# Two macaron transformer layers with gated FFN, gMLP and attention

A Trainium2 kernel in raw Bass, and a series of changes to it. Each change is traced through the code, then its result is given.

The kernel keeps a residual `h` in SBUF and runs six sub-blocks listed in `SUBS`, each with a pre-norm, a projection chain and a post-norm whose result is added back to `h`. Weights and activations of the projections and of attention are split into float32r high and low parts: act makes the high part (dve for `p_hi`, pool for `vp_hi`), dve or pool the low part, and the PE accumulates three product passes. The sync engine streams weight units through two `raw` slots, counted by `raw_loaded`, `hi_ready`, `lo_ready` and `w_used`. Between sub-blocks, `boundary` on act and dve handles two token halves A and B, with pool sharing the sums and residual adds. Every order across engines is an explicit semaphore wait, and many counts grow by a fixed amount per sub-block.

## The inputs

The reference program's inputs, by name, type and shape:

~~~text
x: float32 [1, 512, 1024]
norm_pre: float32 [2, 3, 1024]
norm_post: float32 [2, 3, 1024]
ffn_w_gate: float32 [2, 2, 1024, 2816]
ffn_w_up: float32 [2, 2, 1024, 2816]
ffn_w_down: float32 [2, 2, 2816, 1024]
a_w_in: float32 [1, 1024, 2048]
a_ln_g: float32 [1, 1024]
a_w_s: float32 [1, 8, 128, 128]
a_b_s: float32 [1, 8, 128]
a_w_out: float32 [1, 1024, 1024]
b_w_qkv: float32 [1, 1024, 3072]
b_w_o: float32 [1, 1024, 1024]
~~~

## The kernel

This version passes the check below. Parts that the changes do not touch are left out, as marked.

~~~python
from contextlib import ExitStack
import concourse.bass as bass
from concourse import mybir
from concourse.alu_op_type import AluOpType as ALU
ACT = mybir.ActivationFunctionType
F32 = mybir.dt.float32
F32R = mybir.dt.float32r
BF16 = mybir.dt.bfloat16
P = 128
DM = 1024
KC = DM // P
T = 512
TT = T // P
DFF = 2816
NF = DFF // P
UNIT = 1024
G = 8
RMS_EPS = 1e-6
LN_EPS = 1e-5
HD = 64
HEAD_PAIRS = 8
QSCALE = HD ** -0.5
MASKED = -1e30
BQ = [0, 128, 256, 256]
BOFF = [0, 512, 896, 1152]
BPOS = [(0, 0), (1, 128), (2, 0), (2, 256)]
AW = 1408
PIECES = [(0, 512, 0, 512), (640, 1536, 512, 1408)]
SUBS = [("ffn", 0, 0), ("gmlp", 0, 0), ("ffn", 0, 1), ("ffn", 1, 0), ("attn", 0, 0), ("ffn", 1, 1)]
PAIRS = {"ffn": NF + NF // 2, "gmlp": 12, "attn": 16}
BASE = [sum(PAIRS[k] for k, _, _ in SUBS[:s]) for s in range(len(SUBS) + 1)]
NPAIR = BASE[-1]
NSUB = len(SUBS)
EARLY = 4
LAG = 3
HALF = [slice(0, T // 2), slice(T // 2, T)]
A, B = 0, 1
def build(nc, x, norm_pre, norm_post, w_gate, w_up, w_down, a_w_in, a_ln_g, a_w_s, a_b_s, a_w_out,
          b_w_qkv, b_w_o, out):
    ctx = ExitStack()
    with ctx:
        cursor = [(nc.sbuf_base + 31) // 32 * 32]
        def place(name, shape, dt=F32, at=None):
            n = (4 if dt != BF16 else 2)
            for d in shape[1:]:
                n *= d
            if at is None:
                at = cursor[0]
                cursor[0] += (n + 31) // 32 * 32
            return nc.alloc_sbuf_tensor_at(name, shape, dt, offset=at), at + n
        def sb(name, shape, dt=F32):
            return place(name, shape, dt)[0]
# ... lines 53 to 70 left out
        NG = 12 * KC + KC
# ... lines 72 to 86 left out
        u, a1 = place("u", [P, KC, T], at=after_m)
        v, a1 = place("v", [P, TT, DM], at=a1)
        y_hi, a1 = place("y_hi", [P, KC, T], F32R, at=a1)
        y_lo, a1 = place("y_lo", [P, KC, T], F32R, at=a1)
        wsT, a1 = place("wsT", [P, G, P], at=a1)
        bias_bc, a1 = place("bias_bc", [P, G, P], at=a1)
        vst, a1 = place("vst", [P, 40], at=a1)
        ws_raw, _ = place("ws_raw", [P, G, P], at=region)
        ut, a1 = place("ut", [P, 2, T], at=region + 4096)
        yt, a1 = place("yt", [P, 2, T], at=a1)
        vsq, _ = place("vsq", [P, DM], at=a1)
        e_t, a1 = place("e_t", [P, 2, AW], at=region)
        p_hi, a1 = place("p_hi", [P, 2, AW], F32R, at=a1)
        p_lo, a1 = place("p_lo", [P, 2, AW], F32R, at=a1)
        assert a1 >= after_sq
        o_hi, a1 = place("o_hi", [P, KC, T], F32R, at=a1)
        o_lo, a1 = place("o_lo", [P, KC, T], F32R, at=a1)
        vt, a1 = place("vt", [P, TT, DM], at=a1)
        qk_hi, a1 = place("qk_hi", [P, 2, 2, T], F32R, at=a1)
        qk_lo, a1 = place("qk_lo", [P, 2, 2, T], F32R, at=a1)
        qy, _ = place("qy", [P, 2, T], at=a1)
# ... lines 108 to 115 left out
        psum = ctx.enter_context(nc.psum_tensor("psum", [P, 8 * T], F32))
        bank = [psum[:, i * T:(i + 1) * T] for i in range(8)]
        def sem(name):
            return ctx.enter_context(nc.semaphore(name))
        def halves(name):
            return [sem(name + "_a"), sem(name + "_b")]
# ... lines 122 to 188 left out
        splo_ready = sem("splo_ready")
        loga_ready = sem("loga_ready")
        a_ready = sem("a_ready")
        ahi_ready = sem("ahi_ready")
        alo_ready = sem("alo_ready")
        o_ready = sem("o_ready")
        ohi_ready = sem("ohi_ready")
        olo_ready = sem("olo_ready")
        out_turned = sem("out_turned")
        out_by_act = sem("out_by_act")
        out_by_dve = sem("out_by_dve")
        stored = sem("stored")
        def own_adds(s):
            return 2 if s < NSUB - 1 else 4
        def gain(pre, s, d):
            _, layer, j = SUBS[s]
            j = {"ffn": 2 * j, "gmlp": 1, "attn": 1}[SUBS[s][0]]
            at = (0 if pre else 6 * KC) + (layer if SUBS[s][0] != "attn" else 1) * 3 * KC + j * KC + d
            return gcol[:, at:at + 1]
        def ffn_index(s):
            return sum(k == "ffn" for k, _, _ in SUBS[:s])
# ... lines 210 to 223 left out
        COLS = [slice(0, TT // 2), slice(TT // 2, TT)]
        RBANK = [3, 4]
        XBANK = [(4, 5, 6, 7), (2, 3, 4, 5)]
        HB = [0, 6]
        TURN = [5, 6, 7, 0, 1, 2, 3, 4]
# ... lines 229 to 231 left out
        def _(sp):
            sp.dma_start(g_rows[0:48, :], norm_pre.rearrange("l j (c p) -> (l j c) p", p=P)).then_inc(g_loaded, 16)
            sp.dma_start(g_rows[48:96, :], norm_post.rearrange("l j (c p) -> (l j c) p", p=P)).then_inc(g_loaded, 16)
            sp.dma_start(g_rows[96:104, :], a_ln_g.rearrange("l (c p) -> (l c) p", p=P)).then_inc(g_loaded, 16)
            def load_x(half):
                for tt in (2 * half, 2 * half + 1):
                    sp.dma_start(x_in[:, tt, :], x[0, tt * P:(tt + 1) * P, :]).then_inc(x_loaded[half], 16)
            load_x(A)
            def load(n, par, src, view):
                if not (isinstance(n, int) and n < 2):
                    sp.wait_ge(lo_ready, n - 1)
                sp.dma_start(view(raw[:, par, :]), src).then_inc(raw_loaded[par], 16)
            def by_k(dst):
                return dst.rearrange("p (k f) -> p k f", k=KC)
            def by_half(dst):
                return dst.rearrange("p (k f) -> p k f", k=2)
            def flat(dst):
                return dst
            for s, (kind, layer, j) in enumerate(SUBS):
# ... lines 251 to 270 left out
                def load_v(n, c):
                    for q in range(4):
                        load(n + q, q % 2, w[:, 2 * q:2 * q + 2, v0 + c * T:v0 + (c + 1) * T], by_half)
                if kind == "gmlp":
# ... lines 275 to 277 left out
                    for e in range(2):
                        load(n0 + 6 + e, e, w[:, :, (2 + e) * P:(3 + e) * P], by_k)
                    sp.wait_ge(w_used, n0 + 2)
                    sp.wait_ge(rbc_ready, s + 1)
                    sp.dma_start(ws_raw[:, :, :], a_w_s[0].rearrange("g t s -> t g s")).then_inc(gm_loaded, 16)
                    sp.dma_start(bias_bc[:, :, :].rearrange("p g t -> p (g t)"),
                                 a_b_s[0].rearrange("g t -> (g t)").partition_broadcast(P)).then_inc(gm_loaded, 16)
# ... lines 285 to 288 left out
                else:
# ... lines 290 to 298 left out
                    w_o = b_w_o[0].rearrange("(k p) n -> p k n", p=P)
                    with sp.Fori(0, KC // 2) as i:
                        for c in range(2):
                            load(n0 + 24 + 2 * i + c, c, w_o[:, :, bass.ds((2 * i + c) * P, P)], by_k)
                    continue
                with sp.Fori(0, KC // 2) as i:
                    for c in range(2):
                        load(n1 + 2 * i + c, c, a_w_out[0, bass.ds((2 * i + c) * P, P), :], flat)
            for tt in range(TT):
                sp.wait_ge(out_by_act, (2, 4, 5, 6)[tt])
                if tt >= TT // 2:
                    sp.wait_ge(out_by_dve, tt - 1)
                sp.dma_start(out[0, tt * P:(tt + 1) * P, :], o_tok[:, tt, :]).then_inc(stored, 16)
            sp.wait_ge(stored, 16 * TT)
        @block.gpsimd
        def _(pool):
            pool.memset(ident[:, :], 0.0).then_inc(const_ready, 1)
            pool.memset(ones[:, :], 1.0).then_inc(const_ready, 1)
            pool.memset(eps_col[:, 0:1], RMS_EPS).then_inc(const_ready, 1)
            pool.memset(eps_col[:, 1:2], LN_EPS).then_inc(const_ready, 1)
            pool.memset(tri_f[:, 0, :], -1.0).then_inc(const_ready, 1)
# ... lines 320 to 328 left out
            def pre_sums(s):
                pool.wait_ge(hsq_ready, 8 * s + 3)
                pool.tensor_tensor(sqa[:, :], m[:, 0, :], m[:, 2, :], ALU.add).then_inc(hsum_even, 1)
                for i, d in enumerate((4, 6)):
                    pool.wait_ge(hsq_ready, 8 * s + d + 1)
                    pool.wait_ge(hsum_even, 3 * s + i + 1)
                    pool.tensor_tensor(sqa[:, :], sqa[:, :], m[:, d, :], ALU.add).then_inc(hsum_even, 1)
            def post(s):
                for half in (A, B):
                    hs = HALF[half]
                    for i, d in enumerate(range(1, 5)):
                        pool.wait_ge(msq_ready[half], 8 * s + d + 1)
                        if d > 1:
                            pool.wait_ge(msum_ready[half], 4 * s + i)
                        pool.tensor_tensor(sqa[:, hs], sqa[:, hs] if d > 1 else sq[:, 0, hs], sq[:, d, hs],
                                           ALU.add).then_inc(msum_ready[half], 1)
                for half in (A, B):
                    hs = HALF[half]
                    for d in range(own_adds(s), KC):
                        pool.wait_ge(applied[half], 8 * s + d + 1)
                        pool.tensor_tensor(h[:, d, hs], h[:, d, hs], m[:, d, hs], ALU.add).then_inc(h_ready[half], 1)
            for s, (kind, _, _) in enumerate(SUBS):
                pre_sums(s)
# ... lines 352 to 355 left out
                if kind == "attn":
                    b = BASE[s]
                    def split_unit(pair, par, c):
                        pool.wait_ge(hi_ready, 2 * pair + c + 1)
                        pool.wait_ge(lo_ready, 2 * pair + c)
                        pool.tensor_tensor(w_lo[:, 2 * par + c, :], raw[:, c, :], w_hi[:, 2 * par + c, :].bitcast(F32),
                                           ALU.subtract).then_inc(lo_ready, 1)
                    def stage_v(p):
                        pool.tensor_copy(diag[:, :, :], vt[:, :, bass.ds(p * P, P)]).then_inc(vp_copied, 1)
                        pool.wait_ge(vp_copied, p + 1)
                        pool.tensor_tensor(vp_hi[:, :, :], diag[:, :, :],
                                           ones[:, :].rearrange("p (a n) -> p a n", a=1).broadcast_to([P, TT, P]),
                                           ALU.mult).then_inc(vp_ready, 1)
                        pool.wait_ge(vp_ready, 2 * p + 1)
                        pool.tensor_tensor(vp_lo[:, :, :], diag[:, :, :], vp_hi[:, :, :].bitcast(F32),
                                           ALU.subtract).then_inc(vp_ready, 1)
                    def head_pair(p, par):
                        for e in range(2):
                            split_unit(p + (b + 8), (b + par) % 2, e)
                        pool.wait_ge(o_ready, 2 * p + 2)
                        stage_v(p + 1)
# ... lines 377 to 385 left out
        def _(act):
            def split(pair, par):
                for c in range(2):
                    split_unit(pair, par, c)
            def split_unit(pair, par, c):
                act.wait_ge(raw_loaded[c], 16 * pair + 16)
                if not (isinstance(pair, int) and pair < 2):
                    act.wait_ge(w_used, 2 * pair + (c - 3))
                act.activation(w_hi[:, 2 * par + c, :], raw[:, c, :], ACT.Copy).then_inc(hi_ready, 1)
            def pre_hi(s, d, half):
                act.wait_ge(h_ready[half], 8 * s + d + 1)
                act.activation(xn_hi[:, d, HALF[half]], h[:, d, HALF[half]], ACT.Copy,
                               scale=gain(True, s, d)).then_inc(xhi_ready[half], 1)
            def pre_squares(s):
                for d in range(KC):
                    act.activation(m[:, d, :], h[:, d, :], ACT.Square).then_inc(hsq_ready, 1)
            def pre_root(s):
                act.wait_ge(htotal_ready, s + 1)
                act.activation(std[:, :], bank[2][:, 0:TT], ACT.Sqrt, bias=eps_col[:, 0:1],
                               scale=1.0 / DM).then_inc(std_ready, 1)
            def out_square(s, d, half):
                src = m[:, d, HALF[half]]
                if half == A:
                    act.wait_ge(m_evac[A], 8 * s + d + 1)
                elif SUBS[s][0] == "attn" and d < KC - 2:
                    act.wait_ge(m_evac[B], d + 1)
                else:
                    src = bank[d][:, HALF[B]]
                act.activation(sq[:, d, HALF[half]], src, ACT.Square).then_inc(msq_ready[half], 1)
            def out_b(s, d):
                wait_out(act, s, d, B)
                act.activation(m[:, d, HALF[B]], bank[d][:, HALF[B]], ACT.Copy)
                out_square(s, d, B)
            def out_root(s, half):
                cols = COLS[half]
                if SUBS[s][0] == "ffn":
                    act.wait_ge(mmean_ready[half], ffn_index(s) + 1)
                    act.activation(m_root[:, cols], m_mean[:, cols], ACT.Sqrt, scale=4.0).then_inc(mroot_ready[half], 1)
                else:
                    act.wait_ge(mtotal_ready[half], s + 1)
                    act.activation(m_root[:, cols], bank[2][:, cols], ACT.Sqrt, bias=eps_col[:, 0:1],
                                   scale=1.0 / DM).then_inc(mroot_ready[half], 1)
            def post(s):
                act.preload_act_table(ACT.Sqrt)
                for d in range(KC - 2 if SUBS[s][0] == "attn" else 0, KC):
                    out_square(s, d, A)
            def boundary(s):
                last = s == NSUB
                t = s - 1
                first = KC - 2 if SUBS[t][0] == "attn" else 0
                def hi(d, half):
                    if not last:
                        pre_hi(s, d, half)
                for d in range(first, 3):
                    out_b(t, d)
                out_root(t, A)
                for d in range(max(first, 3), 5):
                    out_b(t, d)
                for i in range(3):
                    hi(i, A)
                    if i + 5 >= first:
                        out_b(t, i + 5)
                for d in range(3, 6):
                    hi(d, A)
                out_root(t, B)
                for d in range(6, KC):
                    hi(d, A)
                if last:
                    return
                b = BASE[s]
                for d in range(KC):
                    hi(d, B)
                    if d == 1:
                        split_unit(b + 1, (b + 1) % 2, 0)
                split_unit(b + 1, (b + 1) % 2, 1)
            def start():
                for d in range(KC):
                    pre_hi(0, d, A)
                split(0, 0)
                for j in range(KC // 2):
                    act.wait_ge(x_turned[B], j + 1)
                    act.activation(h[:, 2 * j:2 * j + 2, HALF[B]],
                                   bank[XBANK[B][j]][:, :].rearrange("p (c t) -> p c t", c=2),
                                   ACT.Copy).then_inc(h_ready[B], 2)
                for d in range(KC):
                    pre_hi(0, d, B)
                split(1, 1)
            def pre_norm(s):
                pre_squares(s)
                split(BASE[s] + 2, BASE[s] % 2)
                pre_root(s)
            act.wait_ge(gains_ready, 1)
            for s, (kind, _, _) in enumerate(SUBS):
# ... lines 479 to 484 left out
                if kind == "ffn":
                    q0 = NF * ffn_index(s)
                    def hidden(f, c, pair):
# ... lines 488 to 493 left out
                        act.wait_ge(y_ready, q0 + f + 1)
                        act.activation(hid_hi[:, bass.ds(f, 1), :], yf[:, c:c + 1, :], ACT.Copy).then_inc(hid_hi_ready, 1)
                    hidden(0, 0, None)
                    hidden(1, 1, b + 3)
# ... lines 498 to 506 left out
                if kind == "gmlp":
                    def v_gelu(c):
                        act.wait_ge(w_used, 2 * b + (6 if c == 0 else 12))
                        act.wait_ge(rstd_ready, s + 1)
                        for tt in range(TT):
                            act.activation(v[:, tt, c * T:(c + 1) * T], bank[4 + tt][:, :], ACT.Gelu,
                                           scale=rstd[:, tt:tt + 1],
                                           accum_out=vst[:, 4 * c + tt:4 * c + tt + 1]).then_inc(v_ready, 1)
                    def u_gelu(i):
                        for c in range(2):
                            act.wait_ge(ut_ready, 2 * i + c + 1)
                            act.activation(u[:, 2 * i + c, :], ut[:, c, :], ACT.Gelu).then_inc(u_ready, 1)
# ... lines 519 to 534 left out
                    act.activation(vst[:, 20:24], vst[:, 16:20], ACT.Sqrt, bias=eps_col[:, 1:2],
                                   scale=1.0 / DM).then_inc(ln_std, 1)
                    act.preload_act_table(ACT.Gelu)
                    act.wait_ge(ws_turned, 1)
                    for q in range(2):
                        act.activation(wsT[:, 4 * q:4 * q + 4, :], bank[4 + q][:, :].rearrange("p (g t) -> p g t", g=4),
                                       ACT.Copy).then_inc(ws_ready, 1)
                    def y_high(g):
                        act.wait_ge(ym_ready, g + 1)
                        act.activation(y_hi[:, g, :], yt[:, g % 2, :], ACT.Copy).then_inc(yhi_ready, 1)
                    u_gelu(2)
                    split(b + 8, b % 2)
                    y_high(0)
                    y_high(1)
                    u_gelu(3)
                    split(b + 9, (b + 9) % 2)
                    for g in range(2, G):
                        y_high(g)
                    split(b + 10, b % 2)
                    split(b + 11, (b + 11) % 2)
                    split(b + 12, b % 2)
                if kind == "attn":
                    def v_out(c):
                        act.wait_ge(w_used, 2 * b + (6 if c == 0 else 12))
                        act.wait_ge(rstd_ready, s + 1)
                        for tt in range(TT):
                            act.activation(vt[:, tt, c * T:(c + 1) * T], bank[4 + tt][:, :], ACT.Copy,
                                           scale=rstd[:, tt:tt + 1]).then_inc(v_ready, 1)
                    def qk_high(p, par, c):
                        act.wait_ge(qy_ready, 2 * p + c + 1)
                        act.activation(qk_hi[:, par, c, :], qy[:, c, :], ACT.Copy,
                                       scale=QSCALE if c == 0 else 1.0).then_inc(qk_hi_ready, 1)
# ... lines 567 to 574 left out
                    def keep_ln(n, e):
                        act.wait_ge(e_step, 4 * n + 3)
                        act.activation(e_t[:, e, :], e_t[:, e, :], ACT.Ln, bias=ones[:, 0:1]).then_inc(e_step, 1)
                    def weights(n, e):
                        act.wait_ge(loga_ready, n + 1)
                        for p0, p1, s0, s1 in PIECES:
                            act.activation(e_t[:, e, s0:s1], psum[:, Z0[e] + p0:Z0[e] + p1], ACT.Exp).then_inc(a_ready, 1)
                    def head_out(n, p, e):
                        act.wait_ge(o_ready, n + 1)
                        rows = slice(HD * e, HD * e + HD)
                        act.activation(o_hi[rows, bass.ds(p, 1), :], bank[6][rows, :].rearrange("p (a n) -> p a n", a=1),
                                       ACT.Copy).then_inc(ohi_ready, 1)
                    def head_pair(p, par, more, last=False):
                        for e in range(2):
# ... lines 589 to 619 left out
                    def squares(d):
                        for half in (A, B):
                            out_square(s, d, half)
                    split(b + 14, b % 2)
                    squares(0)
                    squares(1)
                    split(b + 15, (b + 15) % 2)
                    for d in range(2, 5):
                        squares(d)
                    split_unit(b + 16, b % 2, 0)
                    squares(5)
                    split_unit(b + 16, b % 2, 1)
                post(s)
            boundary(NSUB)
            for q in (0, 1, 2, 3, 5, 7):
                act.wait_ge(out_turned, q + 1)
                act.activation(o_tok[:, q // 2, (q % 2) * T:(q % 2 + 1) * T], bank[TURN[q]][:, :],
                               ACT.Copy).then_inc(out_by_act, 1)
        @block.vector
        def _(dve):
            def split_unit(pair, par, c):
                dve.wait_ge(hi_ready, 2 * pair + c + 1)
                dve.tensor_tensor(w_lo[:, 2 * par + c, :], raw[:, c, :], w_hi[:, 2 * par + c, :].bitcast(F32),
                                  ALU.subtract).then_inc(lo_ready, 1)
            def split(pair, par):
                split_unit(pair, par, 0)
                split_unit(pair, par, 1)
            def pre_lo(s, d, half):
                hs = HALF[half]
                dve.wait_ge(xhi_ready[half], 8 * s + d + 1)
                dve.scalar_tensor_tensor(out=xn_lo[:, d, hs], in0=h[:, d, hs], scalar=gain(True, s, d),
                                         in1=xn_hi[:, d, hs].bitcast(F32), op0=ALU.mult,
                                         op1=ALU.subtract).then_inc(xlo_ready[half], 1)
            def diagonals(inv, tiles):
                for tt in tiles:
                    last = dve.tensor_scalar(diag[:, tt, :], ident[:, :], inv[:, tt:tt + 1], None, ALU.mult)
                return last
            def pre_norm(s):
# ... lines 658 to 669 left out
                if SUBS[s][0] == "ffn":
                    dve.scalar_tensor_tensor(out=e2[:, :], in0=std[:, :], scalar=RMS_EPS, in1=std[:, :],
                                             op0=ALU.mult, op1=ALU.mult).then_inc(e2_ready, 1)
                dve.wait_ge(hbc_ready, s + 1)
                dve.tensor_copy(rbc[:, :], bank[3][:, :]).then_inc(rbc_ready, 1)
# ... lines 675 to 682 left out
            def post(s):
                for d in range(KC - 2 if SUBS[s][0] == "attn" else 0, KC):
                    out_evac(s, d, A)
            def out_mean(s, half):
                if SUBS[s][0] == "ffn":
                    cols = COLS[half]
                    dve.wait_ge(mtotal_ready[half], s + 1)
                    dve.wait_ge(e2_ready, ffn_index(s) + 1)
                    dve.scalar_tensor_tensor(out=m_mean[:, cols], in0=bank[2][:, cols], scalar=1.0 / DM, in1=e2[:, cols],
                                             op0=ALU.mult, op1=ALU.add).then_inc(mmean_ready[half], 1)
            def out_inverse(s, half):
                dve.wait_ge(mroot_ready[half], s + 1)
                dve.reciprocal(m_inv[:, COLS[half]], m_root[:, COLS[half]]).then_inc(minv_ready[half], 1)
                dve.wait_ge(minv_ready[half], s + 1)
                diagonals(m_inv, (2 * half, 2 * half + 1)).then_inc(mdiag_ready[half], 1)
            def step(s, d, half):
                hs = HALF[half]
                dve.scalar_tensor_tensor(out=m[:, d, hs], in0=m[:, d, hs], scalar=gain(False, s, d),
                                         in1=bank[RBANK[half]][:, hs], op0=ALU.mult,
                                         op1=ALU.mult).then_inc(applied[half], 1)
                if d < own_adds(s):
                    dve.wait_ge(applied[half], 8 * s + d + 1)
                    dve.tensor_tensor(h[:, d, hs], h[:, d, hs], m[:, d, hs], ALU.add).then_inc(h_ready[half], 1)
            def boundary(s):
                last = s == NSUB
                t = s - 1
                def lo(d, half):
                    if not last:
                        pre_lo(s, d, half)
                out_mean(t, A)
                out_inverse(t, A)
                dve.wait_ge(mbc_ready[A], t + 1)
                for d in range(KC):
                    step(t, d, A)
                    if d >= LAG:
                        lo(d - LAG, A)
                out_mean(t, B)
                lo(5, A)
                out_inverse(t, B)
                lo(6, A)
                dve.wait_ge(mbc_ready[B], t + 1)
                step(t, 0, B)
                lo(7, A)
                step(t, 1, B)
                for d in range(2, KC):
                    step(t, d, B)
                    if d >= LAG:
                        lo(d - LAG, B)
                if last:
                    return
                b = BASE[s]
                split_unit(b + 1, (b + 1) % 2, 0)
                for d in range(KC - LAG, KC):
                    lo(d, B)
                split_unit(b + 1, (b + 1) % 2, 1)
            def start():
                for j in range(KC // 2):
                    dve.wait_ge(x_turned[A], j + 1)
                    dve.tensor_copy(h[:, 2 * j:2 * j + 2, HALF[A]],
                                    bank[XBANK[A][j]][:, :].rearrange("p (c t) -> p c t", c=2)).then_inc(h_ready[A], 2)
                dve.wait_ge(gains_ready, 1)
                for d in range(4):
                    pre_lo(0, d, A)
                split(0, 0)
                for d in range(4, KC):
                    pre_lo(0, d, A)
                for d in range(KC):
                    pre_lo(0, d, B)
                split(1, 1)
# ... lines 752 to 758 left out
            for s, (kind, _, _) in enumerate(SUBS):
# ... lines 760 to 766 left out
                if kind == "ffn":
                    q0 = NF * ffn_index(s)
                    def hidden(f, c, pair):
                        dve.wait_ge(w_used, 2 * f + (2 * b + 2))
                        dve.tensor_tensor(t1[:, c, :], bank[HB[c]][:, :], rbc[:, :], ALU.mult).then_inc(t1_ready, 1)
                        if pair is not None:
                            split_unit(pair, (b + c) % 2, 0)
                        dve.wait_ge(silu_ready, q0 + f + 1)
                        dve.tensor_tensor(yf[:, c, :], bank[HB[c] + 1][:, :], t1[:, c, :], ALU.mult).then_inc(y_ready, 1)
                        if pair is not None:
                            split_unit(pair, (b + c) % 2, 1)
# ... lines 778 to 791 left out
                if kind == "gmlp":
                    def u_scale(i):
                        pair = b + (0, 3, 6, 7)[i]
                        dve.wait_ge(w_used, 2 * pair + 2)
                        for c in range(2):
                            if i:
                                dve.wait_ge(u_ready, 2 * i + c - 1)
                            dve.tensor_tensor(ut[:, c, :], bank[2 * (i % 2) + c][:, :], rbc[:, :],
                                              ALU.mult).then_inc(ut_ready, 1)
                    def gate_u(g):
                        dve.wait_ge(sp_done, g + 1)
                        dve.wait_ge(gm_loaded, 32)
                        dve.scalar_tensor_tensor(
                            out=yt[:, g % 2, :].rearrange("p (c t) -> p c t", c=TT),
                            in0=bank[4 + g % 4][:, :].rearrange("p (c t) -> p c t", c=TT),
                            scalar=gcol[:, 12 * KC + g:12 * KC + g + 1],
                            in1=bias_bc[:, g:g + 1, :].broadcast_to([P, TT, P]),
                            op0=ALU.mult, op1=ALU.add).then_inc(yt_ready, 1)
                        dve.wait_ge(yt_ready, g + 1)
                        dve.wait_ge(u_ready, g + 1)
                        dve.tensor_tensor(yt[:, g % 2, :], yt[:, g % 2, :], u[:, g, :], ALU.mult).then_inc(ym_ready, 1)
                        dve.wait_ge(yhi_ready, g + 1)
                        dve.tensor_tensor(y_lo[:, g, :], yt[:, g % 2, :], y_hi[:, g, :].bitcast(F32),
                                          ALU.subtract).then_inc(ylo_ready, 1)
                    u_scale(0)
                    split(b + 3, (b + 3) % 2)
                    split(b + 4, b % 2)
                    u_scale(1)
                    split(b + 5, (b + 5) % 2)
                    split(b + 6, b % 2)
                    dve.wait_ge(v_ready, 2 * TT)
                    dve.tensor_tensor(vst[:, 8:12], vst[:, 0:4], vst[:, 4:8], ALU.add).then_inc(ln_step, 1)
                    dve.wait_ge(ln_step, 1)
                    dve.tensor_scalar(vst[:, 12:16], vst[:, 8:12], -1.0 / DM, None, ALU.mult).then_inc(ln_step, 1)
                    split(b + 7, (b + 7) % 2)
                    dve.wait_ge(ln_std, 1)
                    dve.reciprocal(vst[:, 24:28], vst[:, 20:24]).then_inc(ln_step, 1)
                    dve.wait_ge(ln_step, 3)
                    for tt in range(TT):
                        dve.tensor_scalar(v[:, tt, :], v[:, tt, :], vst[:, 12 + tt:13 + tt], vst[:, 24 + tt:25 + tt],
                                          ALU.add, ALU.mult).then_inc(vn_ready, 1)
                    u_scale(2)
                    split(b + 8, b % 2)
                    gate_u(0)
                    gate_u(1)
                    u_scale(3)
                    split(b + 9, (b + 9) % 2)
                    for g in range(2, G):
                        gate_u(g)
                    split(b + 10, b % 2)
                    split(b + 11, (b + 11) % 2)
                    split(b + 12, b % 2)
                if kind == "attn":
                    def qk_out(c, src):
                        dve.tensor_tensor(qy[:, c, :], src[:, :], rbc[:, :], ALU.mult).then_inc(qy_ready, 1)
                    def qk_low(p, par, c):
                        dve.wait_ge(qk_hi_ready, 2 * p + c + 1)
                        dve.scalar_tensor_tensor(
                            out=qk_lo[:, par, c, :], in0=qy[:, c, :], scalar=QSCALE if c == 0 else 1.0,
                            in1=qk_hi[:, par, c, :].bitcast(F32), op0=ALU.mult, op1=ALU.subtract).then_inc(qk_lo_ready, 1)
                    def keep(n, e, between=None):
                        dve.wait_ge(e_step, 4 * n + 4)
                        for p0, p1, s0, s1 in PIECES:
                            dve.scalar_tensor_tensor(out=e_t[:, e, s0:s1], in0=psum[:, Z0[e] + p0:Z0[e] + p1], scalar=0.0,
                                                     in1=e_t[:, e, s0:s1], op0=ALU.max, op1=ALU.add).then_inc(sp_ready, 1)
                        dve.wait_ge(sp_ready, 2 * n + 2)
                        if not (isinstance(n, int) and n < 2):
# ... lines 859 to 865 left out
                    def weights(n, e):
                        dve.wait_ge(a_ready, 2 * n + 2)
                        dve.tensor_copy(p_hi[:, e, :], e_t[:, e, :]).then_inc(ahi_ready, 1)
                        dve.wait_ge(ahi_ready, n + 1)
                        dve.tensor_tensor(p_lo[:, e, :], e_t[:, e, :], p_hi[:, e, :].bitcast(F32),
                                          ALU.subtract).then_inc(alo_ready, 1)
                    def head_out(n, p, e):
                        dve.wait_ge(ohi_ready, n + 1)
                        rows = slice(HD * e, HD * e + HD)
                        dve.tensor_tensor(o_lo[rows, bass.ds(p, 1), :], bank[6][rows, :].rearrange("p (a n) -> p a n", a=1),
                                          o_hi[rows, bass.ds(p, 1), :].bitcast(F32), ALU.subtract).then_inc(olo_ready, 1)
# ... lines 877 to 916 left out
                    def evac(d):
                        for half in (A, B):
                            out_evac(s, d, half)
                    split(b + 14, b % 2)
                    evac(0)
                    evac(1)
                    split(b + 15, (b + 15) % 2)
                    for d in range(2, 5):
                        evac(d)
                    split_unit(b + 16, b % 2, 0)
                    evac(5)
                    split_unit(b + 16, b % 2, 1)
                post(s)
            boundary(NSUB)
            for q in (4, 6):
                dve.wait_ge(out_turned, q + 1)
                dve.tensor_copy(o_tok[:, q // 2, 0:T], bank[TURN[q]][:, :]).then_inc(out_by_dve, 1)
        @block.tensor
        def _(pe):
            def passes(dst, a_hi, a_lo, b_hi, b_lo, start, stop, onto=False):
                pe.matmul(dst, a_hi, b_hi, start=start, stop=False, skip_group_check=onto)
                pe.matmul(dst, a_hi, b_lo, start=False, stop=False, skip_group_check=onto)
                return pe.matmul(dst, a_lo, b_hi, start=False, stop=stop, skip_group_check=onto)
            def split_ready(pair):
                pe.wait_ge(lo_ready, 2 * pair + 2)
            def totals(dst, squares, tiles, waits=None):
                for i, x2 in enumerate(squares):
                    if waits and i:
                        waits(i)
                    for tt in tiles:
                        last = pe.matmul(dst[:, tt:tt + 1], x2[:, tt * P:(tt + 1) * P], ones[:, 0:1],
                                         start=i == 0 and tt == tiles[0], stop=i == len(squares) - 1,
                                         skip_group_check=True)
                return last
            def pre_total(s):
                pe.wait_ge(hsum_even, 3 * s + 3)
                pe.wait_ge(hsum_odd, 3 * s + 3)
                totals(bank[2], [sqa, sqb], range(TT)).then_inc(htotal_ready, 1)
            def pre_broadcast(s):
                pe.wait_ge(hdiag_ready, s + 1)
                pe.matmul(bank[3][:, :], ones[:, :], diag[:, :, :].rearrange("p c t -> p (c t)"), start=True,
                          stop=True).then_inc(hbc_ready, 1)
            def out_total(s, half):
                pe.wait_ge(msum_ready[half], 4 * s + 4)
                if half == A:
                    pe.wait_ge(msq_ready[B], 8 * s + 3)
                else:
                    pe.wait_ge(mroot_ready[A], s + 1)
                totals(bank[2], [sqa, sq[:, 5, :], sq[:, 6, :], sq[:, 7, :]], (2 * half, 2 * half + 1),
                       lambda i: pe.wait_ge(msq_ready[half], 8 * s + 5 + i)).then_inc(mtotal_ready[half], 1)
            def out_broadcast(s, half):
                pe.wait_ge(mdiag_ready[half], s + 1)
                pe.wait_ge(msq_ready[B], 8 * s + RBANK[half] + 1)
                pe.matmul(bank[RBANK[half]][:, HALF[half]], ones[:, :],
                          diag[:, 2 * half:2 * half + 2, :].rearrange("p c t -> p (c t)"), start=True, stop=True,
                          skip_group_check=True).then_inc(mbc_ready[half], 1)
            def first_pair(s, pair, at):
                par = pair % 2
                split_ready(pair)
# ... lines 976 to 1021 left out
            def tokens_pair(pair, half):
                for c in range(2):
                    tokens_unit(pair, half, c)
# ... lines 1025 to 1086 left out
            for s, (kind, _, _) in enumerate(SUBS):
# ... lines 1088 to 1101 left out
                    def hidden_free(d):
                        if d in HB:
                            pe.wait_ge(y_ready, q0 + NF - 1 + (d == HB[1]))
# ... lines 1105 to 1120 left out
                if kind == "gmlp":
# ... lines 1122 to 1130 left out
                    def mix(g):
                        if g >= 4:
                            pe.wait_ge(yt_ready, g - 3)
                        for c in range(TT):
                            last = pe.matmul(bank[4 + g % 4][:, c * P:(c + 1) * P], v[:, c, g * P:(g + 1) * P],
                                             wsT[:, g, :], start=True, stop=True)
                        last.then_inc(sp_done, 1)
# ... lines 1138 to 1148 left out
                    def mixed_free(d):
                        if d >= 4:
                            pe.wait_ge(yt_ready, d + 1)
                    for k in range(6):
                        if k % 2 == 0:
                            split_ready(b + 8 + k // 2)
                        pe.wait_ge(ylo_ready, k + 1)
                        project_unit((b + k // 2) % 2, k % 2, y_hi[:, k, :], y_lo[:, k, :], k == 0,
                                     mixed_free if k == 0 else None)
                    split_ready(b + 11)
                    pe.wait_ge(ylo_ready, KC)
                    project_last(s, (b + 11) % 2, y_hi[:, 6:8, :], y_lo[:, 6:8, :])
                if kind == "attn":
# ... lines 1162 to 1200 left out
                    def from_heads(par, c, dst, k, start, stop):
                        w = slice(k * P, (k + 1) * P)
                        return passes(dst[:, :], w_hi[:, 2 * par + c, w], w_lo[:, 2 * par + c, w],
                                      o_hi[:, k, :], o_lo[:, k, :], start, stop)
                    def done_pairs(d):
                        return (2 * HEAD_PAIRS - EARLY + d) // 2
# ... lines 1207 to 1261 left out
                    def norm_a(s, d, i):
                        if (d, i) == (KC - 2, 4):
                            out_total(s, A)
                        if (d, i) == (KC - 1, 2):
                            out_broadcast(s, A)
                    for half in (A, B):
                        for d in (KC - 2, KC - 1):
# ... lines 1269 to 1273 left out
                            last = output_half(bank[d], half, [
                                (w_hi[:, slot, k * P:(k + 1) * P], w_lo[:, slot, k * P:(k + 1) * P],
                                 o_hi[:, k, :], o_lo[:, k, :], k == 0) for k in range(KC)],
                                lambda i: norm_a(s, d, i) if half == B else None)
                            last.then_inc(acc_done[A] if half == A else w_used, 1)
            out_total(NSUB - 1, B)
            out_broadcast(NSUB - 1, B)
            for q in range(2 * TT):
                if q % TT == 0:
                    pe.wait_ge(h_ready[q // TT], 8 * NSUB + 8)
                for c in range(4):
                    last = pe.transpose(bank[TURN[q]][:, c * P:(c + 1) * P],
                                        h[:, 4 * (q % 2) + c, (q // 2) * P:(q // 2 + 1) * P], ident[:, :])
                last.then_inc(out_turned, 1)
_INS = ["x", "norm_pre", "norm_post", "ffn_w_gate", "ffn_w_up", "ffn_w_down", "a_w_in", "a_ln_g", "a_w_s",
        "a_b_s", "a_w_out", "b_w_qkv", "b_w_o"]
def kernel(**inputs):
    import numpy as _np
    import concourse.bacc as _bacc
    from concourse import mybir as _mybir
# ... lines 1294 to 1296 left out
    for name in _INS:
        a = _np.ascontiguousarray(inputs[name])
        arrays[f"in_{name}_dram"] = a
        args.append(nc.dram_tensor(f"in_{name}_dram", a.shape, _mybir.dt.from_np(a.dtype), kind="ExternalInput").ap())
    args.append(nc.dram_tensor("out_dram", (1, T, DM), F32, kind="ExternalOutput").ap())
# ... lines 1302 to 1305 left out
~~~

## The check

Each version is built for the chip and then run in the instruction-level simulator with its race detector on. The run must end, and the outputs must be finite and agree with the reference within bounds. A version can fail by a data race (a PSUM bank conflict among them), a semaphore race, a deadlock, NaN or inf, wrong values, a read of memory that it has not written, or a refusal by the build. The simulator fills memory that was never written with NaN and refuses most reads of bytes that still belong to an earlier tile.

## Change 1, to the kernel above

~~~diff
--- before.py
+++ after.py
@@ -32,7 +32,8 @@
 NPAIR = BASE[-1]
 NSUB = len(SUBS)
 EARLY = 4
-LAG = 3
+LAG = 2
+SUMMED = [7, 5]
 HALF = [slice(0, T // 2), slice(T // 2, T)]
 A, B = 0, 1
 def build(nc, x, norm_pre, norm_post, w_gate, w_up, w_down, a_w_in, a_ln_g, a_w_s, a_b_s, a_w_out,
@@ -336,10 +337,10 @@
             def post(s):
                 for half in (A, B):
                     hs = HALF[half]
-                    for i, d in enumerate(range(1, 5)):
+                    for i, d in enumerate(range(1, SUMMED[half])):
                         pool.wait_ge(msq_ready[half], 8 * s + d + 1)
                         if d > 1:
-                            pool.wait_ge(msum_ready[half], 4 * s + i)
+                            pool.wait_ge(msum_ready[half], (SUMMED[half] - 1) * s + i)
                         pool.tensor_tensor(sqa[:, hs], sqa[:, hs] if d > 1 else sq[:, 0, hs], sq[:, d, hs],
                                            ALU.add).then_inc(msum_ready[half], 1)
                 for half in (A, B):
@@ -439,13 +440,12 @@
                 for d in range(first, 3):
                     out_b(t, d)
                 out_root(t, A)
-                for d in range(max(first, 3), 5):
+                for d in range(max(first, 3), 6):
                     out_b(t, d)
-                for i in range(3):
+                for i in range(2):
                     hi(i, A)
-                    if i + 5 >= first:
-                        out_b(t, i + 5)
-                for d in range(3, 6):
+                    out_b(t, i + 6)
+                for d in range(2, 6):
                     hi(d, A)
                 out_root(t, B)
                 for d in range(6, KC):
@@ -713,11 +713,10 @@
                 out_inverse(t, A)
                 dve.wait_ge(mbc_ready[A], t + 1)
                 for d in range(KC):
-                    step(t, d, A)
                     if d >= LAG:
                         lo(d - LAG, A)
+                    step(t, d, A)
                 out_mean(t, B)
-                lo(5, A)
                 out_inverse(t, B)
                 lo(6, A)
                 dve.wait_ge(mbc_ready[B], t + 1)
@@ -725,9 +724,8 @@
                 lo(7, A)
                 step(t, 1, B)
                 for d in range(2, KC):
+                    lo(d - LAG, B)
                     step(t, d, B)
-                    if d >= LAG:
-                        lo(d - LAG, B)
                 if last:
                     return
                 b = BASE[s]
@@ -957,13 +955,14 @@
                 pe.matmul(bank[3][:, :], ones[:, :], diag[:, :, :].rearrange("p c t -> p (c t)"), start=True,
                           stop=True).then_inc(hbc_ready, 1)
             def out_total(s, half):
-                pe.wait_ge(msum_ready[half], 4 * s + 4)
+                pe.wait_ge(msum_ready[half], (SUMMED[half] - 1) * (s + 1))
                 if half == A:
                     pe.wait_ge(msq_ready[B], 8 * s + 3)
                 else:
                     pe.wait_ge(mroot_ready[A], s + 1)
-                totals(bank[2], [sqa, sq[:, 5, :], sq[:, 6, :], sq[:, 7, :]], (2 * half, 2 * half + 1),
-                       lambda i: pe.wait_ge(msq_ready[half], 8 * s + 5 + i)).then_inc(mtotal_ready[half], 1)
+                rest = [sq[:, d, :] for d in range(SUMMED[half], KC)]
+                totals(bank[2], [sqa] + rest, (2 * half, 2 * half + 1),
+                       lambda i: pe.wait_ge(msq_ready[half], 8 * s + SUMMED[half] + i)).then_inc(mtotal_ready[half], 1)
             def out_broadcast(s, half):
                 pe.wait_ge(mdiag_ready[half], s + 1)
                 pe.wait_ge(msq_ready[B], 8 * s + RBANK[half] + 1)
~~~

LAG drops to 2, the pool's share of the square sums becomes SUMMED[half], act's boundary moves out_b calls earlier, and dve's boundary issues each lo before the step of its turn. Two things are to be checked: whether msum_ready and msq_ready thresholds in post and out_total match the increments made for each half, and whether every lo(d - LAG) waits only on xhi_ready increments that need no later step.

`SUMMED = [7, 5]` makes pool's loop run d = 1 to 6 for half A and d = 1 to 4 for half B. Each trip increments `msum_ready[half]` once, so a sub adds 6 and 4, which is `SUMMED[half] - 1`. With i = d - 1, the in-loop wait counts the trips already made, and `out_total` waits for 6 * (s + 1) or 4 * (s + 1). The PE then adds slice 7 for A at `msq_ready[A]` 8s + 8, and slices 5 to 7 for B at 8s + 6 to 8s + 8. Every slice enters once, after its square.

On dve, half A issues lo(0) to lo(5) in its loop and lo(6), lo(7) after it; half B closes with `range(6, 8)`. lo(d - 2) stands behind step d - 1, while hi(d - 2) needs `h_ready` only through step d - 2. hi(5, A) precedes `out_root(t, B)` on act, so lo(5, A) does not need dve's later `out_mean(t, B)`. `out_b(t, 4)` stands ahead of hi(0, A), so pool finishes its B sums before hi(2, A) needs its adds.

Verdict: it passes the check.

Result: the version passed the check.

## Change 2, to the kernel above

~~~diff
--- before.py
+++ after.py
@@ -195,8 +195,8 @@
         ohi_ready = sem("ohi_ready")
         olo_ready = sem("olo_ready")
         out_turned = sem("out_turned")
-        out_by_act = sem("out_by_act")
-        out_by_dve = sem("out_by_dve")
+        out_even = sem("out_even")
+        out_odd = sem("out_odd")
         stored = sem("stored")
         def own_adds(s):
             return 2 if s < NSUB - 1 else 4
@@ -305,9 +305,8 @@
                     for c in range(2):
                         load(n1 + 2 * i + c, c, a_w_out[0, bass.ds((2 * i + c) * P, P), :], flat)
             for tt in range(TT):
-                sp.wait_ge(out_by_act, (2, 4, 5, 6)[tt])
-                if tt >= TT // 2:
-                    sp.wait_ge(out_by_dve, tt - 1)
+                sp.wait_ge(out_even, tt + 1)
+                sp.wait_ge(out_odd, tt + 1)
                 sp.dma_start(out[0, tt * P:(tt + 1) * P, :], o_tok[:, tt, :]).then_inc(stored, 16)
             sp.wait_ge(stored, 16 * TT)
         @block.gpsimd
@@ -631,10 +630,9 @@
                     split_unit(b + 16, b % 2, 1)
                 post(s)
             boundary(NSUB)
-            for q in (0, 1, 2, 3, 5, 7):
+            for q in range(1, 2 * TT, 2):
                 act.wait_ge(out_turned, q + 1)
-                act.activation(o_tok[:, q // 2, (q % 2) * T:(q % 2 + 1) * T], bank[TURN[q]][:, :],
-                               ACT.Copy).then_inc(out_by_act, 1)
+                act.activation(o_tok[:, q // 2, T:2 * T], bank[TURN[q]][:, :], ACT.Copy).then_inc(out_odd, 1)
         @block.vector
         def _(dve):
             def split_unit(pair, par, c):
@@ -928,9 +926,9 @@
                     split_unit(b + 16, b % 2, 1)
                 post(s)
             boundary(NSUB)
-            for q in (4, 6):
+            for q in range(0, 2 * TT, 2):
                 dve.wait_ge(out_turned, q + 1)
-                dve.tensor_copy(o_tok[:, q // 2, 0:T], bank[TURN[q]][:, :]).then_inc(out_by_dve, 1)
+                dve.tensor_copy(o_tok[:, q // 2, 0:T], bank[TURN[q]][:, :]).then_inc(out_even, 1)
         @block.tensor
         def _(pe):
             def passes(dst, a_hi, a_lo, b_hi, b_lo, start, stop, onto=False):
@@ -1281,6 +1279,8 @@
             for q in range(2 * TT):
                 if q % TT == 0:
                     pe.wait_ge(h_ready[q // TT], 8 * NSUB + 8)
+                if q == 2 * TT - 1:
+                    pe.wait_ge(out_even, 1)
                 for c in range(4):
                     last = pe.transpose(bank[TURN[q]][:, c * P:(c + 1) * P],
                                         h[:, 4 * (q % 2) + c, (q // 2) * P:(q // 2 + 1) * P], ident[:, :])
~~~

The final evacuation is regrouped so that dve copies every even q and act every odd q, counted on out_even and out_odd, with a new PE wait before the last transposes. Two things are to be checked: whether out_even and out_odd at tt + 1 cover both column halves of o_tok[:, tt, :] before its store, and whether the PE wait on out_even can be met without the transposes behind it.

`o_tok[:, tt, :]` has two column halves: q = 2 * tt fills 0:T and q = 2 * tt + 1 fills T:2T. dve runs q = 0, 2, 4, 6 and act q = 1, 3, 5, 7, each in program order on a strict FIFO queue. The (tt + 1)-th increment of `out_even` belongs to q = 2 * tt, and that of `out_odd` to q = 2 * tt + 1. The store's two waits at tt + 1 therefore cover both halves.

The PE waits for `out_even` 1 at q = 7. That increment is dve's copy for q = 0, which waits for `out_turned` 1, made by the first group of transposes. dve reaches the copy after `boundary(NSUB)`, whose last PE input is `out_broadcast(NSUB - 1, B)`, issued before the transposes. Nothing behind q = 7 is needed.

`TURN` names eight distinct banks, so no copy meets a later transpose. Bank 4 is written at q = 7, behind the wait for `h_ready[B]` 56; pool's last add into that count waits for `applied[B]` 48, after dve's final step has read the bank.

Verdict: it passes the check.

Result: the version passed the check.

## Change 3, to the kernel above

~~~diff
--- before.py
+++ after.py
@@ -455,7 +455,7 @@
                 b = BASE[s]
                 for d in range(KC):
                     hi(d, B)
-                    if d == 1:
+                    if d == 3:
                         split_unit(b + 1, (b + 1) % 2, 0)
                 split_unit(b + 1, (b + 1) % 2, 1)
             def start():
~~~

In act's boundary, the first split_unit of pair b + 1 moves from after hi(1, B) to after hi(3, B). Two things are to be checked: whether h_ready[B] can reach what hi(2, B) and hi(3, B) wait for while that split is still outstanding, and whether hi_ready still counts the units in the order in which split_unit on dve waits for them.

In half B dve issues step 0, `lo(7, A)`, step 1, step 2, step 3 and only then lo(0, B), since LAG is 3. hi(2, B) waits for `h_ready[B]` 8s + 3 and hi(3, B) for 8s + 4. The first two adds are dve's own; slices 2 and 3 are pool's, after `applied[B]` 8t + 3 and 8t + 4 from steps 2 and 3. `lo(7, A)` ahead of them needs hi(7, A), which act issues before any hi of half B. dve's first `split_unit(b + 1, ...)` comes only after step 7 and lo(4, B). So `h_ready[B]` reaches both values with the split outstanding.

`hi_ready` is incremented by act's `split_unit`; the hi calls passed over increment `xhi_ready[B]`. The units still go (b + 1, 0), then (b + 1, 1), and dve waits for 2b + 3 and 2b + 4, which name those same units. Act's first unit now follows hi(3, B), and its own waits are `raw_loaded[0]` and `w_used` 2b - 1, neither fed by dve's half-B steps. hi(4, B), which lo(4, B) needs, therefore follows without a circle.

Verdict: it passes the check.

Result: the version passed the check.

## Change 4, on top of change 1

This one passes the check and is taken as given; a later change starts from it.

~~~diff
--- before.py
+++ after.py
@@ -32,7 +32,7 @@
 NPAIR = BASE[-1]
 NSUB = len(SUBS)
 EARLY = 4
-LAG = 2
+ORDER = "S0 S1 L0 S2 L1 S3 S4 L2 S5 L3 S6 L4 S7 L5 L6 L7".split()
 SUMMED = [7, 5]
 HALF = [slice(0, T // 2), slice(T // 2, T)]
 A, B = 0, 1
@@ -94,8 +94,8 @@
         vst, a1 = place("vst", [P, 40], at=a1)
         ws_raw, _ = place("ws_raw", [P, G, P], at=region)
         ut, a1 = place("ut", [P, 2, T], at=region + 4096)
-        yt, a1 = place("yt", [P, 2, T], at=a1)
         vsq, _ = place("vsq", [P, DM], at=a1)
+        yt, _ = place("yt", [P, 4, T], at=a1)
         e_t, a1 = place("e_t", [P, 2, AW], at=region)
         p_hi, a1 = place("p_hi", [P, 2, AW], F32R, at=a1)
         p_lo, a1 = place("p_lo", [P, 2, AW], F32R, at=a1)
@@ -455,7 +455,7 @@
                 b = BASE[s]
                 for d in range(KC):
                     hi(d, B)
-                    if d == 1:
+                    if d == 3:
                         split_unit(b + 1, (b + 1) % 2, 0)
                 split_unit(b + 1, (b + 1) % 2, 1)
             def start():
@@ -541,14 +541,16 @@
                                        ACT.Copy).then_inc(ws_ready, 1)
                     def y_high(g):
                         act.wait_ge(ym_ready, g + 1)
-                        act.activation(y_hi[:, g, :], yt[:, g % 2, :], ACT.Copy).then_inc(yhi_ready, 1)
+                        act.activation(y_hi[:, g, :], yt[:, g % 4, :], ACT.Copy).then_inc(yhi_ready, 1)
                     u_gelu(2)
                     split(b + 8, b % 2)
                     y_high(0)
                     y_high(1)
                     u_gelu(3)
+                    y_high(2)
+                    y_high(3)
                     split(b + 9, (b + 9) % 2)
-                    for g in range(2, G):
+                    for g in range(4, G):
                         y_high(g)
                     split(b + 10, b % 2)
                     split(b + 11, (b + 11) % 2)
@@ -712,26 +714,31 @@
                 out_mean(t, A)
                 out_inverse(t, A)
                 dve.wait_ge(mbc_ready[A], t + 1)
-                for d in range(KC):
-                    if d >= LAG:
-                        lo(d - LAG, A)
-                    step(t, d, A)
-                out_mean(t, B)
-                out_inverse(t, B)
-                lo(6, A)
+                for name in ORDER[:-1]:
+                    d = int(name[1])
+                    if name[0] == "L":
+                        lo(d, A)
+                    else:
+                        step(t, d, A)
+                        if d == KC - 2:
+                            out_mean(t, B)
+                        if d == KC - 1:
+                            out_inverse(t, B)
                 dve.wait_ge(mbc_ready[B], t + 1)
-                step(t, 0, B)
-                lo(7, A)
-                step(t, 1, B)
-                for d in range(2, KC):
-                    lo(d - LAG, B)
-                    step(t, d, B)
+                for name in ORDER[:-2]:
+                    d = int(name[1])
+                    if name[0] == "L":
+                        lo(d, B)
+                    else:
+                        step(t, d, B)
+                        if d == 0:
+                            lo(KC - 1, A)
                 if last:
                     return
                 b = BASE[s]
                 split_unit(b + 1, (b + 1) % 2, 0)
-                for d in range(KC - LAG, KC):
-                    lo(d, B)
+                lo(KC - 2, B)
+                lo(KC - 1, B)
                 split_unit(b + 1, (b + 1) % 2, 1)
             def start():
                 for j in range(KC // 2):
@@ -796,20 +803,24 @@
                                 dve.wait_ge(u_ready, 2 * i + c - 1)
                             dve.tensor_tensor(ut[:, c, :], bank[2 * (i % 2) + c][:, :], rbc[:, :],
                                               ALU.mult).then_inc(ut_ready, 1)
-                    def gate_u(g):
+                    def gate(g):
                         dve.wait_ge(sp_done, g + 1)
                         dve.wait_ge(gm_loaded, 32)
+                        if g >= 4:
+                            dve.wait_ge(ylo_ready, g - 3)
                         dve.scalar_tensor_tensor(
-                            out=yt[:, g % 2, :].rearrange("p (c t) -> p c t", c=TT),
+                            out=yt[:, g % 4, :].rearrange("p (c t) -> p c t", c=TT),
                             in0=bank[4 + g % 4][:, :].rearrange("p (c t) -> p c t", c=TT),
                             scalar=gcol[:, 12 * KC + g:12 * KC + g + 1],
                             in1=bias_bc[:, g:g + 1, :].broadcast_to([P, TT, P]),
                             op0=ALU.mult, op1=ALU.add).then_inc(yt_ready, 1)
+                    def gated(g):
                         dve.wait_ge(yt_ready, g + 1)
                         dve.wait_ge(u_ready, g + 1)
-                        dve.tensor_tensor(yt[:, g % 2, :], yt[:, g % 2, :], u[:, g, :], ALU.mult).then_inc(ym_ready, 1)
+                        dve.tensor_tensor(yt[:, g % 4, :], yt[:, g % 4, :], u[:, g, :], ALU.mult).then_inc(ym_ready, 1)
+                    def y_low(g):
                         dve.wait_ge(yhi_ready, g + 1)
-                        dve.tensor_tensor(y_lo[:, g, :], yt[:, g % 2, :], y_hi[:, g, :].bitcast(F32),
+                        dve.tensor_tensor(y_lo[:, g, :], yt[:, g % 4, :], y_hi[:, g, :].bitcast(F32),
                                           ALU.subtract).then_inc(ylo_ready, 1)
                     u_scale(0)
                     split(b + 3, (b + 3) % 2)
@@ -830,12 +841,25 @@
                                           ALU.add, ALU.mult).then_inc(vn_ready, 1)
                     u_scale(2)
                     split(b + 8, b % 2)
-                    gate_u(0)
-                    gate_u(1)
+                    gate(0)
+                    gate(1)
+                    for g in range(2):
+                        gated(g)
+                    for g in range(2):
+                        y_low(g)
                     u_scale(3)
-                    split(b + 9, (b + 9) % 2)
+                    for g in range(2, 6):
+                        gate(g)
+                    gated(2)
+                    gated(3)
                     for g in range(2, G):
-                        gate_u(g)
+                        y_low(g)
+                        if g + 4 < G:
+                            gate(g + 4)
+                        if g + 2 < G:
+                            gated(g + 2)
+                        if g == 3:
+                            split(b + 9, (b + 9) % 2)
                     split(b + 10, b % 2)
                     split(b + 11, (b + 11) % 2)
                     split(b + 12, b % 2)
~~~

## Change 5, to the kernel above

~~~diff
--- before.py
+++ after.py
@@ -32,7 +32,8 @@
 NPAIR = BASE[-1]
 NSUB = len(SUBS)
 EARLY = 4
-LAG = 3
+LAG = 2
+SUMMED = [7, 5]
 HALF = [slice(0, T // 2), slice(T // 2, T)]
 A, B = 0, 1
 def build(nc, x, norm_pre, norm_post, w_gate, w_up, w_down, a_w_in, a_ln_g, a_w_s, a_b_s, a_w_out,
~~~

LAG goes from 3 to 2 and a list SUMMED is defined, with no other line altered. Two things are to be checked: whether the half-A loop in dve's boundary together with the fixed lo calls after it issues each lo(d, A) exactly once per boundary, and whether the half-B loop together with range(KC - LAG, KC) issues each lo(d, B) exactly once.

dve's half-A loop runs d = 0 to 7 and calls `lo(d - LAG, A)` when d >= LAG. With LAG at 2 that is lo(0, A) to lo(5, A). The lines behind it still call `lo(5, A)`, `lo(6, A)` and `lo(7, A)`, so lo(5, A) is issued twice, first at s = 1. Half B issues lo(0, B) to lo(5, B) in its loop and 6 and 7 from `range(KC - LAG, KC)`, each once.

Both lo(5, A) calls write `xn_lo[:, 5, HALF[A]]` and wait for `xhi_ready[A]` at 8 + 5 + 1 = 14. That count comes from hi(5, A), behind pool's add, behind step(0, 5, A), which dve issued well before the first lo(5, A). Between the two calls stands only `out_mean(t, B)`; it waits for `mtotal_ready[B]` and `e2_ready`, and `out_total` for `msum_ready`, `mroot_ready` and `msq_ready`. No lo increments any of these, and the kernel above passes with `out_mean(t, B)` ahead of lo(5, A), so the PE's total cannot stand behind that lo. The second write is unordered with the first: a data race.

The rewritten bytes are equal on a chip. `xlo_ready[A]` also gains nine instead of eight, a fault only later waits could meet.

Verdict: it fails with a data race.

Result: the version failed with a data race.

~~~text
RaceCondition: Single-core race (core 0)
WRITE(xn_lo_51) without proper synchronization with prior op WRITE(xn_lo_51) which is DVE instruction #197, but this WRITE is only synchronized with DVE instructions through #192.
Prior Instruction I-2802 : DVE TensorScalarPtr wait:S[xhi_ready_a]>=14 out=[dt.float32r@xn_lo_51_set+2560:[[4096, 128], [1, 256]]] in=[dt.float32@h_49_set+2560:[[4096, 128], [1, 256]], dt.float32@gcol_65_set+13:[[104, 128], [1, 1]], dt.float32@xn_hi_50_set+2560:[[4096, 128], [1, 256]]] op0=AluOpType.mult reverse0=False op1=AluOpType.subtract reverse1=False apply_transpose=False is_tensor_scalar_addr=False is_scalar_tensor_tensor=True is_tensor_tensor_scan=False negate_second_output=False  update:S[xlo_ready_a]++1
[cut]
~~~

## Change 6, on top of change 4

~~~diff
--- before.py
+++ after.py
@@ -806,8 +806,6 @@
                     def gate(g):
                         dve.wait_ge(sp_done, g + 1)
                         dve.wait_ge(gm_loaded, 32)
-                        if g >= 4:
-                            dve.wait_ge(ylo_ready, g - 3)
                         dve.scalar_tensor_tensor(
                             out=yt[:, g % 4, :].rearrange("p (c t) -> p c t", c=TT),
                             in0=bank[4 + g % 4][:, :].rearrange("p (c t) -> p c t", c=TT),
~~~

The wait on ylo_ready that gate made for g of 4 and above is removed, leaving its waits on sp_done and gm_loaded. Two things are to be checked: whether y_low(g - 4) is ordered before gate(g) overwrites the same yt slot on dve, and whether act's y_high(g - 4) has finished reading that slot by a wait dve has already passed.

dve issues y_low(0), y_low(1), `u_scale(3)`, then gate(2) to gate(5). y_low(0) reads `yt[:, 0, :]` and gate(4) writes `yt[:, 4 % 4, :]`, the same slot. y_low(0) reports its end only on `ylo_ready`. The waits dve passes in between are `yhi_ready` 2, `w_used`, `u_ready` 5 and 6, `sp_done` 3 to 5 and `gm_loaded` 32. `yhi_ready` 2 leads back through y_high(1) to gated(1), the dve instruction just before y_low(0). `sp_done` 5 is mix(4), which waited for `yt_ready` 1, and `u_ready` 6 goes back to `u_scale(2)`. None of them covers y_low(0).

Act's side holds: y_low(0) waited for `yhi_ready` 1, so y_high(0) had read the slot.

gate(4)'s write is thus unordered with dve's own read in y_low(0), and the detector finds a data race on yt. The Trainium skill's page "VectorE: DVE Perf Modes" says that one intervening DVE op removes the same-engine hazard it measured; that hazard is a read after a write, while this is a write after a read with five ops between, and the check demands a wait for it.

Verdict: it fails with a data race.

Result: the version failed with a data race.

~~~text
RaceCondition: Single-core race (core 0)
WRITE(yt_89) without proper synchronization with prior op READ(yt_89) which is DVE instruction #264, but this WRITE is only synchronized with DVE instructions through #263.
Prior Instruction I-2967 : DVE TensorTensor wait:S[yhi_ready]>=1 out=[dt.float32r@y_lo_82_set:[[4096, 128], [1, 512]]] in=[dt.float32@yt_89_set:[[2048, 128], [1, 512]], dt.float32@y_hi_81_set:[[4096, 128], [1, 512]]] op=AluOpType.subtract  update:S[ylo_ready]++1
[cut]
~~~

## Change 7, on top of change 1

~~~diff
--- before.py
+++ after.py
@@ -455,7 +455,7 @@
                 b = BASE[s]
                 for d in range(KC):
                     hi(d, B)
-                    if d == 1:
+                    if d == 3:
                         split_unit(b + 1, (b + 1) % 2, 0)
                 split_unit(b + 1, (b + 1) % 2, 1)
             def start():
~~~

In act's boundary, the first split_unit of pair b + 1 moves from after hi(1, B) to after hi(3, B), while dve issues lo(d - LAG, B) before step(t, d, B). Two things are to be checked: whether hi(2, B) and hi(3, B) wait only on steps that dve reaches without that split, and whether dve's split_unit wait on hi_ready still names the same unit.

dve's half B goes step 0, `lo(7, A)`, step 1, lo(0, B), step 2, lo(1, B), step 3, lo(2, B), step 4 and so on to step 7. hi(2, B) waits for `h_ready[B]` 8s + 3 and hi(3, B) for 8s + 4, pool's adds behind `applied[B]` from steps 2 and 3. Those steps stand behind lo(0, B) and lo(1, B), which need hi(0, B) and hi(1, B), both ahead of hi(2, B) on act. dve's `split_unit(b + 1, ...)` comes only after step 7. Neither hi needs the split.

`hi_ready` is incremented by act's `split_unit`, and the two hi calls passed over increment `xhi_ready[B]`. The units keep the order (b + 1, 0), (b + 1, 1), so dve's waits for 2b + 3 and 2b + 4 name them as printed.

hi(4, B) and hi(5, B), needed by lo(4, B) and lo(5, B), now sit directly behind the first unit on act. That unit waits for `raw_loaded[0]` and `w_used` 2b - 1, fed by the load queue and the PE's work on sub t, not by half-B steps.

Verdict: it passes the check.

Result: the version passed the check.

## Change 8, on top of change 7

~~~diff
--- before.py
+++ after.py
@@ -724,8 +724,9 @@
                 lo(7, A)
                 step(t, 1, B)
                 for d in range(2, KC):
-                    lo(d - LAG, B)
                     step(t, d, B)
+                    if d >= LAG:
+                        lo(d - LAG, B)
                 if last:
                     return
                 b = BASE[s]
~~~

In dve's half-B loop, step(t, d, B) now comes before lo(d - LAG, B), and the lo is guarded by d >= LAG. Two things are to be checked: whether the loop and the closing range(KC - LAG, KC) still issue each lo(d, B) exactly once and in order for xlo_ready[B], and whether each lo's xhi_ready[B] wait can be met by the steps issued so far.

The loop runs d = 2 to 7 and LAG is 2, so the guard `d >= LAG` is true on every trip. It issues lo(0, B) to lo(5, B), and after `split_unit(b + 1, (b + 1) % 2, 0)` the closing `range(KC - LAG, KC)` issues lo(6, B) and lo(7, B). That is eight calls in rising order, so `xlo_ready[B]` gains exactly 8 per boundary, and each slice of `xn_lo` in half B is written once.

lo(d - 2, B) waits for `xhi_ready[B]` 8s + d - 1, act's hi(d - 2, B). That call waits for `h_ready[B]` 8s + d - 1: dve's adds in steps 0 and 1, and pool's adds up to slice d - 2, each behind `applied[B]`. dve has issued steps 0 to d by then, two more than needed.

On act, `split_unit` of unit (b + 1, 0) stands between hi(3, B) and hi(4, B). It waits for `raw_loaded[0]` and `w_used` 2b - 1, and no lo or step of half B feeds either. lo(4, B) and lo(5, B) are therefore reached, and dve's own `split_unit` wait for `hi_ready` 2b + 3 is already satisfiable.

Verdict: it passes the check.

Result: the version passed the check.
